# Two-layer forward pass: gated recurrent mixers, dense FFN, top-2 routed experts

A Trainium2 kernel in raw Bass, and a series of changes to it. Each change is traced through the code, then its result is given.

The kernel carries 512 tokens of width 1024 in `RES` through two layers: a gated recurrent mixer with a dense FFN, then a mixer with an eight-expert top-2 mixture. SP streams weight units into `raw`, ScalarE and VectorE split them into `whi` and `wlo`, and TensorE multiplies the split weights by split activations in `XN` into `PS`. The norms ahead of each mixer and FFN run block by block: squares on ScalarE, means and scaling on VectorE, the power on Pool, then transposes on TensorE. Pool also zero-fills and scatters the token lists in `l_rows`, and stores expert results to `y_rows`. All order between engines and DMAs comes from counted semaphores held in `s`, and several views of `OV` share bytes at different phases.

## The inputs

The reference program's inputs, by name, type and shape:

~~~text
x: float32 [1, 512, 1024]
norm_mix_g: float32 [2, 1024]
w_in: float32 [2, 1024, 2560]
conv_a_w: float32 [2, 3, 512]
conv_a_b: float32 [2, 512]
conv_b_w: float32 [2, 4, 512]
conv_b_b: float32 [2, 512]
lru_w_r: float32 [2, 8, 64, 64]
lru_b_r: float32 [2, 512]
lru_w_i: float32 [2, 8, 64, 64]
lru_b_i: float32 [2, 512]
lru_lambda: float32 [2, 512]
mix_out_g: float32 [2, 1024]
w_out: float32 [2, 1024, 1024]
norm_ffn_g: float32 [2, 1024]
ffn_w1: float32 [1, 1024, 3072]
ffn_w3: float32 [1, 1024, 3072]
ffn_w2: float32 [1, 3072, 1024]
router_w: float32 [1, 1024, 8]
expert_w1: float32 [1, 8, 1024, 3584]
expert_w3: float32 [1, 8, 1024, 3584]
expert_w2: float32 [1, 8, 3584, 1024]
final_g: float32 [1024]
~~~

## The kernel

This version passes the check below. Parts that the changes do not touch are left out, as marked.

~~~python
from contextlib import ExitStack
import concourse.bass as bass
from concourse import mybir
P = 128
F32 = mybir.dt.float32
F32R = mybir.dt.float32r
U32 = mybir.dt.uint32
I32 = mybir.dt.int32
ALU = mybir.AluOpType
ACT = mybir.ActivationFunctionType
AX = mybir.AxisListType.X
D = 1024
T = 512
KD = D // P
TB = T // P
LAYERS = 2
DC = 512
JT = DC // P
E = 8
EPS = 1e-6
RAW, CONV = 3, 6
UNIT = 2048
MIX_UNITS = 14
SECTIONS = (3, 4, 2, 0, 1)
OUT_ORDER = (0, 2, 3, 1)
FFN_G, MOE_G = 3072 // 256, 3584 // 256
HALF = T // 2
WIN = 176
EXT = WIN - P
GROUP = 512
GROUPS = 3584 // GROUP
UNITS = 6 * GROUPS
LEAD = 5
MORE = (2 * T - 1) // WIN
DEEP = (T - 1) // WIN
VIS = E + MORE + 1
F0 = 2
FFN_BASE = MIX_UNITS
MIX1_BASE = FFN_BASE + 2 * 3 * FFN_G
MOE_BASE = MIX1_BASE + MIX_UNITS
MOE_F = F0 + 2 * 2 * FFN_G
BIG = 3.0e38
assert EXT <= P // 2
assert UNITS % CONV == 0 and CONV % RAW == 0 and CONV == 6
C_CAW, C_CAB, C_CBW, C_CBB, C_BR, C_BI, C_LAM, C_MG, C_END = 0, 24, 32, 64, 72, 80, 88, 96, 112
C_HBR, C_HBI, C_SP2 = 0, 8, 16
def build_program(nc, x, norm_mix_g, w_in, conv_a_w, conv_a_b, conv_b_w, conv_b_b, lru_w_r, lru_b_r,
                  lru_w_i, lru_b_i, lru_lambda, mix_out_g, w_out, norm_ffn_g, ffn_w1, ffn_w3, ffn_w2,
                  router_w, expert_w1, expert_w3, expert_w2, final_g, out):
    with ExitStack() as ctx:
        def sb(name, shape, dt):
            return ctx.enter_context(nc.sbuf_tensor(name, shape, dt))
        def sem(name):
            return ctx.enter_context(nc.semaphore(name))
# ... lines 55 to 57 left out
        XN = sb("XN", [P, 2, KD, T], F32R)
        RES = sb("RES", [P, TB, D], F32)
        OV = sb("OV", [P, 8192], F32)
# ... lines 61 to 67 left out
        RW = sb("RW", [P, KD, 2 * E], F32R)
        SM = sb("SM", [P, 64], F32)
# ... lines 70 to 77 left out
        PS = ctx.enter_context(nc.psum_tensor("PS", [P, 8, 512], F32))
        mhalf, eps1, tiny, warm = (small[:, i:i + 1] for i in range(4))
        Y = OV[:, 0:4096].rearrange("p (t n) -> p t n", t=KD)
# ... lines 81 to 83 left out
        BD = OV[:, 7168:8192].rearrange("p (g j n) -> p g j n", g=2, j=JT)
# ... lines 85 to 90 left out
        XF = XN.rearrange("p a k n -> p (a k n)")
        XX = XF[:, 0:2 * KD * WIN].rearrange("p (a k n) -> p a k n", a=2, k=KD)
        hidH, hidL, hidE = (XF[:, 3 * D + GROUP * i:3 * D + GROUP * i + GROUP] for i in range(3))
        hidH3, hidL3, hidE3 = (v.rearrange("p (t n) -> p t n", n=P) for v in (hidH, hidL, hidE))
        c1, s1, sl, c3, hm = (OV[:, 512 * i:512 * i + 512].rearrange("p (b n) -> p b n", b=2) for i in range(5))
        gath = OV[:, 2560:4608].rearrange("p (b n) -> p b n", b=2)
        yt = OV[:, 4608:6656].rearrange("p (b n) -> p b n", b=2)
        c1c = OV[:, 0:2048].rearrange("p (b n) -> p b n", b=2)
        sA, hM = (OV[:, GROUP * i:GROUP * i + GROUP] for i in range(2))
        low, up1, hv = (OV[:, 4 * WIN * i:4 * WIN * (i + 1)].rearrange("p (t n) -> p t n", n=WIN) for i in range(3))
        gF = OV[:, 7168:8192]
        rt = [OV[:, 6656 + 32 * i:6688 + 32 * i] for i in range(16)]
        r3 = [v.rearrange("p (b e) -> p b e", b=TB) for v in rt]
        eio = r3[15]
        vec = rt[14]
        m1, i1, m2, i2, gd, zero8 = (vec[:, a:b] for a, b in ((0, 4), (4, 8), (8, 12), (12, 16), (16, 20), (24, 32)))
        extra, cum, cumx, cbase = (rt[12][:, 8 * i:8 * i + 8] for i in range(4))
        pre = OV[:, 6848:6888]
        pos = OV[:, 6912:6952]
        lamw = OV[:, 6656:6784]
        LT = OV[:, 5632:6144]
        S0 = OV[:, 4608:4608 + TB * WIN].rearrange("p (b n) -> p b n", b=TB)
        slots, tokf = OV[:, 5376:5376 + WIN], OV[:, 5568:5568 + TB]
        praw = OV[:, 6784:6848].rearrange("p (k e) -> p k e", k=KD)
        e_T = PS[:, 2:4, :].rearrange("p a (k n) -> p (a k) n", n=P)
        x_tok = nc.dram_tensor("x_tok", [T, D], F32)
        y_rows = nc.dram_tensor("y_rows", [VIS * WIN, D], F32)
        l_rows = nc.dram_tensor("l_rows", [WIN * VIS, 1], U32)
        names = """small_ok x0 x1 x2 x3 raw00 raw01 raw10 raw11 raw20 raw21 prm_in bd_in gB0_in gB_in gF_in rw_in
          const_ok bd_zero step prm_T prm_ok lam_exp sp_ok rw_hi rw_ok warm_up
          ss_done mean_done rs_done xt_done xT_done xhi_done xlo_done x_stored
          hi_done lo_done z_done xc_ready gr_used gc_used xa_used gate_done tr_done ti_done T_done S_done
          yout_done sq_done stat_done rt_done yn_done yhi_done ylo_done wout_done res_done
          w1_done w3_done w2_done c1_done s1_done sl_done c3_done s3_done hm_done hh_done hl_done
          hid_zero unit_used up_half a_free h_done T_ready hid_hi hid_ok w1_low w1_sum w1_silu w3_low w3_sum
          y_part y_evac gath_in gT_done ghi_done glo_done y_stored
          log_done log_sb log_T first_sel first_list gd_ok gate_exp sel_ok pos_done addr_ok list_zero zero_out list_out lists_in idx_ok turns sizes_ok table_ok
          fin0 fin1 fin2 fin3 fin_acc fin_ready out_done""".split()
        s = {n: sem(n) for n in names}
        def lanes(v):
            return v.rearrange("(k p) n -> p k n", p=P)
# ... lines 132 to 135 left out
        base_of = (0, MIX1_BASE)
        def x_home(n):
            q, b = n // TB, n % TB
            if q == 0:
                return x4[:, b, :]
            return xa[:, b, :] if q == 2 and b < 2 else xt[:, b % 2, :]
        def x_banks(n):
            b = n % 2
            return slice(2 * b, 2 * b + 2) if n // 2 == TB else slice(4 + 2 * b, 6 + 2 * b)
# ... lines 145 to 152 left out
        Y_TILES = ((4, 5, 0, 1), (6, 7, 2, 3))
        OUT_TILES = (0, 1, 4, 5, 6, 7, 2, 3)
        done_at = {t: i for i, t in enumerate(Y_TILES[0] + Y_TILES[1])}
        def half(h):
            return slice(h * UNIT // 2, (h + 1) * UNIT // 2)
        def pair(p):
            return slice(2 * p, 2 * p + 2)
        def bank(i):
            return 2 * (i % 2)
        def stat_banks(p):
            return slice(4, 6) if p == 3 else slice(6, 8)
        def mix_gate(eng, l, i):
            if i >= CONV:
                eng.wait_ge(s["z_done"], 10 * l + i - CONV + 1)
            elif l > 0:
                for n in ("w1_done", "w3_done", "w2_done"):
                    eng.wait_ge(s[n], MOE_F)
        def group_gate(eng, part, f, df):
            eng.wait_ge(s[("w1_done", "w3_done", "w2_done")[part]], df + (f - 2))
        def unit_free(eng, du, n):
            eng.wait_ge(s["unit_used"], du + (n + 1))
# ... lines 174 to 191 left out
        def _(sp):
            def load(u0, du, src, parts):
                for h in range(2):
                    if not (isinstance(du, int) and u0 + du < RAW):
                        sp.wait_ge(s["lo_done"], du * 2 + (2 * (u0 - RAW) + h + 1))
                    sp.dma_start(raw[:, u0 % RAW, half(h)].rearrange("p (a b) -> p a b", a=parts // 2),
                                 src[:, h * parts // 2:(h + 1) * parts // 2, :]).then_inc(s[f"raw{u0 % RAW}{h}"], 16)
            for b in range(TB):
                sp.dma_start(RES[:, b, :], x[0, b * P:(b + 1) * P, :]).then_inc(s[f"x{b}"], 16)
                if b == 1:
                    sp.dma_start(gB, norm_mix_g[0].partition_broadcast(P)).then_inc(s["gB0_in"], 16)
            def mixer_units(l):
                for i in range(10):
                    if l == 0 and i == 2:
                        for v, c in rows:
                            sp.dma_start(prow[c:c + v.shape[0], :], v).then_inc(s["prm_in"], 16)
                        sp.dma_start(praw, router_w[0].rearrange("(k p) e -> p k e", p=P)).then_inc(s["rw_in"], 16)
                    c = SECTIONS[i % 5] * DC + (i // 5) * 256
                    load(base_of[l] + i, 0, win_v[l][:, :, c:c + 256], KD)
                for i, o in enumerate(OUT_ORDER):
                    load(base_of[l] + 10 + i, 0, wout_v[l][:, 2 * o:2 * o + 2, :], 2)
            def group(u0, du, g, a1, a3, a2):
                load(u0, du, a1(bass.ds(g * 256, 256)), KD)
                load(u0 + 1, du, a3(bass.ds(g * 256, 256)), KD)
                load(u0 + 2, du, a2(bass.ds(g * 2, 2)), 2)
            def expert(i, e):
                def up_units(v, n0, g, du):
                    for q in range(2):
                        load(MOE_BASE + n0 + q, du,
                             v[:, bass.ds(e, 1), 4 * q:4 * q + 4, bass.ds(g * GROUP, GROUP)]
                             .rearrange("p e k n -> p (e k) n"), 4)
                def down_units(n0, g, du):
                    for q in range(2):
                        load(MOE_BASE + n0 + q, du,
                             e2_v[:, bass.ds(e, 1), bass.ds(g * 4 + 2 * q, 2), :]
                             .rearrange("p e k n -> p (e k) n"), 2)
# ... lines 228 to 254 left out
            for b in range(TB):
                sp.wait_ge(s["fin_ready"], b + 1)
                sp.dma_start(out[0, b * P:(b + 1) * P, :], RES[:, b, :]).then_inc(s["out_done"], 16)
            sp.wait_ge(s["out_done"], 16 * TB)
        @block.scalar
        def _(act):
            act.wait_ge(s["small_ok"], 3)
            act.activation(warm, mhalf, ACT.Square).then_inc(s["warm_up"], 1)
            for n in ("c1_done", "sl_done", "c3_done", "hh_done"):
                act.sem_inc(s[n], F0)
            act.sem_inc(s["a_free"], 1)
            def split(u0, du, q, halves=(0, 1)):
                r = u0 % RAW
                for h in halves:
                    act.wait_ge(s[f"raw{r}{h}"], q * 16 + 16 * (u0 // RAW + 1))
                    act.activation(whi[:, u0 % CONV, half(h)], raw[:, r, half(h)],
                                   ACT.Copy).then_inc(s["hi_done"], 1)
            def mix_split(l, i):
                mix_gate(act, l, i)
                split(base_of[l] + i, 0, 0)
            def squares(n, scratch):
                if n >= 2:
                    act.wait_ge(s["ss_done"], n - 1)
                act.activation(scratch, RES[:, n % TB, :], ACT.Square,
                               accum_out=SM[:, n:n + 1]).then_inc(s["ss_done"], 1)
            def x_hi(n):
                b = n % TB
                act.wait_ge(s["xT_done"], n + 1)
                src = PS[:, x_banks(n), :].rearrange("p a (k n) -> p (a k) n", n=P)
                act.activation(XN[:, 0, :, b * P:(b + 1) * P], src, ACT.Copy).then_inc(s["xhi_done"], 1)
            def start_norm():
                for b in range(TB):
                    act.wait_ge(s[f"x{b}"], 16)
                    squares(b, PS[:, 2 * (b % 2):2 * (b % 2) + 2, :].rearrange("p a n -> p (a n)"))
                for h in range(2):
                    x_hi(h)
                    split(0, 0, 0, (h,))
# ... lines 292 to 294 left out
            def second_norm():
                x_hi(2 * TB)
                x_hi(2 * TB + 1)
                for b in (2, 3):
                    act.wait_ge(s["y_evac"], b + 1)
                    squares(2 * TB + b, junk[:, b % 2, :])
                x_hi(2 * TB + 2)
                x_hi(2 * TB + 3)
            def norm(q, ready):
                for b in range(TB):
                    act.wait_ge(*ready(b))
                    squares(q * TB + b, junk[:, b % 2, :])
                    for n in ((), (), (0, 1), (2,))[b]:
                        x_hi(q * TB + n)
                if q == 1:
                    act.wait_ge(s["wout_done"], TB)
                    split(FFN_BASE + 2, 0, 0)
                    act.activation(warm, mhalf, ACT.Silu).then_inc(s["warm_up"], 1)
                x_hi(q * TB + TB - 1)
            def lru(l, jj, c):
# ... lines 315 to 329 left out
            def pair_squares(l, p):
                act.wait_ge(s["yout_done"], 8 * l + 2 * p + 2)
                if l + p:
                    act.wait_ge(s["stat_done"], 4 * l + p)
                t = Y_TILES[p // 2][2 * (p % 2)]
                act.activation(sq, Y[:, t:t + 2, :], ACT.Square).then_inc(s["sq_done"], 1)
            def pair_root(l, p):
                act.wait_ge(s["stat_done"], 4 * l + p + 1)
                v = PS[:, stat_banks(p), :]
                act.activation(v, v, ACT.Sqrt, bias=eps1).then_inc(s["rt_done"], 1)
            def y_hi(l, t):
                act.wait_ge(s["yn_done"], 8 * l + done_at[t] + 1)
                act.activation(XN[:, 0, t, :], Y[:, t, :], ACT.Copy).then_inc(s["yhi_done"], 1)
            def mixer(l):
                for jj in range(2):
# ... lines 345 to 357 left out
                    act.activation(Y[:, 2 * jj:2 * jj + 2, :], PS[:, b:b + 2, :],
                                   ACT.Copy).then_inc(s["gc_used"], 1)
                    mix_split(l, 8 + 5 * jj)
                    lru(l, jj, 1)
# ... lines 362 to 377 left out
            def hidden(u0, du, q, f0, df, n):
                def ahead(i, k):
                    unit, h = (3 * i + k) // 2, (3 * i + k) % 2
                    group_gate(act, unit % 3, f0 + 2 + 2 * (unit // 3), df)
                    split(u0 + unit, du, q, (h,))
                for i in range(4):
                    b, f = i % 2, f0 + i
                    act.wait_ge(s["w1_done"], df + (f + 1))
                    act.activation(c1[:, b, 0:n], PS[:, b, n:2 * n], ACT.Copy).then_inc(s["c1_done"], 1)
                    ahead(i, 0)
                    act.wait_ge(s["s1_done"], df + (f + 1))
                    act.activation(sl[:, b, 0:n], s1[:, b, 0:n], ACT.Silu).then_inc(s["sl_done"], 1)
                    act.wait_ge(s["w3_done"], df + (f + 1))
                    act.activation(c3[:, b, 0:n], PS[:, 2 + b, n:2 * n], ACT.Copy).then_inc(s["c3_done"], 1)
                    ahead(i, 1)
                    act.wait_ge(s["hm_done"], df + (f + 1))
                    act.wait_ge(s["w2_done"], df + (f - 1))
                    act.activation(hid[:, b, 0:n], hm[:, b, 0:n], ACT.Copy).then_inc(s["hh_done"], 1)
                    ahead(i, 2)
            def x_split(i):
                act.wait_ge(s["gT_done"], i * 2 + 1)
                for b in range(2):
                    act.activation(XX[:, 0, 4 * b:4 * b + 4, 0:P], PS[:, b, :].rearrange("p (k n) -> p k n", n=P),
                                   ACT.Copy).then_inc(s["ghi_done"], 1)
            def x_split_ext(i):
                act.wait_ge(s["gT_done"], i * 2 + 2)
                act.activation(XX[:, 0, :, P:WIN], e_T[:, :, 0:EXT], ACT.Copy).then_inc(s["ghi_done"], 1)
            def m_split(i, g, *ns):
                du = i * UNITS + g * 6
                for n in ns:
                    unit_free(act, du, n)
                    split(MOE_BASE + n, du, i * (UNITS // RAW) + g * 2)
            def silu(i, g, n):
                act.wait_ge(s["unit_used"], i * UNITS + g * 6 + (CONV + n))
                act.wait_ge(s["h_done"], i * GROUPS + g + 1)
                act.activation(sA, PS[:, 0, :], ACT.Silu).then_inc(s["a_free"], 1)
            def hidden_hi(i, g, bk):
                act.wait_ge(s["T_ready"], i * GROUPS + g + 1)
                act.activation(hidH, PS[:, bk, :], ACT.Copy).then_inc(s["hid_hi"], 1)
            def low_columns(i, g, u, part):
                for p in range(2):
                    if p == 0:
                        act.wait_ge(s["up_half"], i * (2 * GROUPS) + g * 2 + (part + 1))
                    else:
                        act.wait_ge(s["unit_used"], i * UNITS + g * 6 + (CONV + u))
                    act.activation(low[:, pair(p), :], PS[:, pair(p), WIN:2 * WIN],
                                   ACT.Copy).then_inc(s[("w1_low", "w3_low")[part]], 1)
            def heavy_silu(i, g):
                for p in range(2):
                    act.wait_ge(s["w1_sum"], i * (2 * GROUPS) + g * 2 + (p + 1))
                    act.activation(up1[:, pair(p), :], up1[:, pair(p), :], ACT.Silu).then_inc(s["w1_silu"], 1)
            def heavy_hi(i, g, used):
                act.wait_ge(s["h_done"], i * GROUPS + g + 2)
                act.wait_ge(s["unit_used"], i * UNITS + g * 6 + (CONV + used))
                act.activation(hidH3, hv[:, :, 0:P], ACT.Copy)
                act.activation(hidE3[:, :, 0:EXT], hv[:, :, P:WIN], ACT.Copy).then_inc(s["hid_hi"], 1)
# ... lines 434 to 471 left out
            def visit(i, ext):
# ... lines 473 to 478 left out
                m_split(i, GROUPS - 1, 7, 8, 9, 10)
                act.wait_ge(s["unit_used"], i * UNITS + (CONV + UNITS))
                act.wait_ge(s["y_stored"], i * 32 + 16)
                if ext:
                    act.activation(yt[0:EXT, 1, :].rearrange("p (a n) -> p a n", a=2), PS[64:64 + EXT, 6:8, :],
                                   ACT.Copy).then_inc(s["y_part"], 1)
                else:
                    act.sem_inc(s["y_part"], 1)
                act.activation(yt[:, 0, :].rearrange("p (a n) -> p a n", a=2), PS[:, 4:6, :],
                               ACT.Copy).then_inc(s["y_evac"], 1)
            for l in range(LAYERS):
                if l == 0:
# ... lines 491 to 499 left out
                if l == 0:
                    act.wait_ge(s["rw_in"], 16)
                    act.activation(RW[:, :, 0:E], praw, ACT.Copy).then_inc(s["rw_hi"], 1)
                    act.wait_ge(s["sp_ok"], 1)
                mixer(l)
# ... lines 505 to 508 left out
                if l:
                    act.wait_ge(s["wout_done"], 2 * TB)
                    for a, b in ((0, TB - 1), (TB - 1, TB)):
                        act.wait_ge(s["log_done"], b)
                        act.activation(LT[0:E, a * P:b * P], PS[0:E, a // 3, a * P:b * P], ACT.Copy).then_inc(s["log_sb"], 1)
                    for i in range(2, LEAD):
                        split(nxt + i, 0, 0)
# ... lines 516 to 531 left out
            for t in range(4):
                act.activation(hidE3[:, t, :], ident[:, :], ACT.Copy).then_inc(s["hid_zero"], 1)
            act.wait_ge(s["hid_zero"], 4)
            first_windows(act, visit)
# ... lines 536 to 540 left out
        def _(dve):
# ... lines 542 to 546 left out
            def step(ins):
                steps[0] += 1
                ins.then_inc(s["step"], 1)
                dve.wait_ge(s["step"], steps[0])
            def split(u0, du, halves=(0, 1)):
                w = u0 % CONV
                for h in halves:
                    dve.wait_ge(s["hi_done"], du * 2 + (2 * u0 + h + 1))
                    dve.tensor_tensor(wlo[:, w, half(h)], raw[:, u0 % RAW, half(h)], whi[:, w, half(h)].bitcast(F32),
                                      ALU.subtract).then_inc(s["lo_done"], 1)
            def mix_split(l, i):
                mix_gate(dve, l, i)
                split(base_of[l] + i, 0)
            def mean(n):
                dve.wait_ge(s["ss_done"], n + 1)
                dve.tensor_scalar(SM[:, 20 + n:21 + n], SM[:, n:n + 1], 1.0 / D, EPS, ALU.mult,
                                  ALU.add).then_inc(s["mean_done"], 1)
            def x_lo(n):
                b = n % TB
                dve.wait_ge(s["xhi_done"], n + 1)
                src = PS[:, x_banks(n), :].rearrange("p a (k n) -> p (a k) n", n=P)
                cols = slice(b * P, (b + 1) * P)
                dve.tensor_tensor(XN[:, 1, :, cols], src, XN[:, 0, :, cols].bitcast(F32),
                                  ALU.subtract).then_inc(s["xlo_done"], 1)
            def scaled(n):
                dve.wait_ge(s["rs_done"], n + 1)
                dve.scalar_tensor_tensor(x_home(n), RES[:, n % TB, :], SM[:, 40 + n:41 + n], gB, ALU.mult,
                                         ALU.mult).then_inc(s["xt_done"], 1)
            def start_norm():
                mean(0)
                dve.wait_ge(s["gB0_in"], 16)
                scaled(0)
                for n in (1, 2):
# ... lines 580 to 586 left out
                split(1, 0)
                x_lo(2)
                x_lo(3)
            def second_norm():
                for b in (2, 3):
                    mean(2 * TB + b)
                    scaled(2 * TB + b)
                x_lo(2 * TB + 2)
                x_lo(2 * TB + 3)
            def norm(q, add):
                for b in range(TB):
                    n = q * TB + b
                    if add:
                        add(b)
                    mean(n)
                    if b == 0:
                        dve.wait_ge(s["gB_in"], 16 * q)
                    if b >= 2:
                        dve.wait_ge(s["xT_done"], n - 1)
                        if q == 3:
                            dve.wait_ge(s["x_stored"], 16 * (b - 1))
                    scaled(n)
                    for m in ((), (), (0, 1), (2,))[b]:
                        x_lo(q * TB + m)
                if q == 1:
                    split(FFN_BASE + 2, 0)
                x_lo(q * TB + TB - 1)
# ... lines 614 to 647 left out
            def y_lo(l, t):
                dve.wait_ge(s["yhi_done"], 8 * l + OUT_TILES.index(t) + 1)
                dve.tensor_tensor(XN[:, 1, t, :], Y[:, t, :], XN[:, 0, t, :].bitcast(F32),
                                  ALU.subtract).then_inc(s["ylo_done"], 1)
            def mixer(l):
                for jj in range(2):
# ... lines 654 to 661 left out
                    if l + jj == 0:
# ... lines 663 to 665 left out
                        dve.tensor_tensor(RW[:, :, E:2 * E], praw, RW[:, :, 0:E].bitcast(F32),
                                          ALU.subtract).then_inc(s["rw_ok"], 1)
                    mix_split(l, 6 + 5 * jj)
                    if jj:
# ... lines 670 to 702 left out
            def add_mixer(l):
                def add(b):
                    dve.wait_ge(s["wout_done"], TB * l + b + 1)
                    p = 2 * (b % 2)
                    dve.tensor_tensor(RES[:, b, :].rearrange("p (a n) -> p a n", a=2),
                                      RES[:, b, :].rearrange("p (a n) -> p a n", a=2), PS[:, p:p + 2, :],
                                      ALU.add).then_inc(s["res_done"], 1)
                return add
            def hidden(u0, du, f0, df, n):
                def ahead(i, k):
                    unit, h = (3 * i + k) // 2, (3 * i + k) % 2
                    group_gate(dve, unit % 3, f0 + 2 + 2 * (unit // 3), df)
                    split(u0 + unit, du, (h,))
# ... lines 716 to 733 left out
            def x_split(i):
                for b in range(2):
                    dve.wait_ge(s["ghi_done"], i * 3 + (b + 1))
                    k = slice(4 * b, 4 * b + 4)
                    dve.tensor_tensor(XX[:, 1, k, 0:P], PS[:, b, :].rearrange("p (k n) -> p k n", n=P),
                                      XX[:, 0, k, 0:P].bitcast(F32), ALU.subtract).then_inc(s["glo_done"], 1)
            def x_split_ext(i):
                dve.wait_ge(s["ghi_done"], i * 3 + 3)
                dve.tensor_tensor(XX[:, 1, :, P:WIN], e_T[:, :, 0:EXT], XX[:, 0, :, P:WIN].bitcast(F32),
                                  ALU.subtract).then_inc(s["glo_done"], 1)
            def m_split(i, g, *ns):
                du = i * UNITS + g * 6
                for n in ns:
                    unit_free(dve, du, n)
                    split(MOE_BASE + n, du)
            def gated(i, g, n):
                t = i * GROUPS + g
                dve.wait_ge(s["unit_used"], i * UNITS + g * 6 + (CONV + n))
                dve.wait_ge(s["a_free"], t + 2)
                dve.tensor_tensor(hM, PS[:, 2, :], sA, ALU.mult).then_inc(s["h_done"], 1)
            def hidden_lo(i, g, bk):
                dve.wait_ge(s["hid_hi"], i * GROUPS + g + 1)
                dve.tensor_tensor(hidL, PS[:, bk, :], hidH.bitcast(F32), ALU.subtract).then_inc(s["hid_ok"], 1)
# ... lines 757 to 765 left out
            def heavy_lo(i, g):
                dve.wait_ge(s["hid_hi"], i * GROUPS + g + 1)
                dve.tensor_tensor(hidL3, hv[:, :, 0:P], hidH3.bitcast(F32), ALU.subtract)
                dve.tensor_tensor(hidE3[:, :, 64:64 + EXT], hv[:, :, P:WIN], hidE3[:, :, 0:EXT].bitcast(F32),
                                  ALU.subtract).then_inc(s["hid_ok"], 1)
# ... lines 771 to 874 left out
            def each(v):
                return v.unsqueeze(2).broadcast_to([P, TB, E])
            def every(v):
                return v.unsqueeze(1).broadcast_to([P, TB, E])
            L = PS[:, 2, 0:TB * E].rearrange("p (b e) -> p b e", b=TB)
# ... lines 880 to 882 left out
            def pick(v, m, i, mask):
                step(dve.tensor_reduce(m, v, AX, ALU.max))
                step(dve.tensor_tensor(eq, v, each(m), ALU.is_equal))
                step(dve.scalar_tensor_tensor(eq, eio, -float(E), eq, ALU.add, ALU.mult))
                step(dve.tensor_reduce(i, eq, AX, ALU.min))
                step(dve.scalar_tensor_tensor(mask, eio, -float(E), each(i), ALU.add, ALU.is_equal))
# ... lines 889 to 964 left out
            further_windows(dve, visit, True)
            dve.wait_ge(s["gF_in"], 16)
            def add_experts(b):
                g1, g2 = (OV[:, D * (j % 7):D * (j % 7) + D] for j in (2 * b, 2 * b + 1))
                dve.wait_ge(s[f"fin{b}"], 32)
                step(dve.scalar_tensor_tensor(RES[:, b, :], g1, gates[:, 0, b:b + 1], RES[:, b, :], ALU.mult, ALU.add))
                dve.scalar_tensor_tensor(RES[:, b, :], g2, gates[:, 1, b:b + 1], RES[:, b, :], ALU.mult,
                                         ALU.add).then_inc(s["fin_acc"], 1)
            def finish(b):
                n = 4 * TB + b
                dve.wait_ge(s["rs_done"], n + 1)
                dve.scalar_tensor_tensor(RES[:, b, :], RES[:, b, :], SM[:, 40 + n:41 + n], gF, ALU.mult,
                                         ALU.mult).then_inc(s["fin_ready"], 1)
# ... lines 978 to 987 left out
        def _(pool):
            def rsqrt(n):
                pool.wait_ge(s["mean_done"], n + 1)
                pool.tensor_tensor(SM[:, 40 + n:41 + n], SM[:, 20 + n:21 + n], mhalf, ALU.pow).then_inc(s["rs_done"], 1)
            def gain(q, g):
                pool.dma_start(gB, g.partition_broadcast(P)).then_inc(s["gB_in"], 16)
            def gate_weights(l):
                for n, w in enumerate((lru_w_r, lru_w_i)):
                    v = w[l].rearrange("(j two) d e -> two d j e", two=2)
                    for h in range(2):
                        pool.dma_start(BD[64 * h:64 * h + 64, n, :, 64 * h:64 * h + 64], v[h]).then_inc(s["bd_in"], 16)
            k = [0]
            def made(ins):
                k[0] += 1
                ins.then_inc(s["bd_zero"], 1)
            pool.memset(mhalf, -0.5).then_inc(s["small_ok"], 1)
            pool.memset(eps1, EPS).then_inc(s["small_ok"], 1)
            pool.memset(tiny, 1e-30).then_inc(s["small_ok"], 1)
            made(pool.memset(ident[:, :], 0.0))
            made(pool.memset(tri[:, :], 1.0))
# ... lines 1008 to 1022 left out
            pool.sem_inc(s["const_ok"], 1)
            pool.wait_ge(s["small_ok"], 3)
            for n in range(TB):
                rsqrt(n)
            gate_weights(0)
            pool.wait_ge(s["yout_done"], 6)
            gain(1, norm_ffn_g[0])
            for n in range(TB, 2 * TB):
                rsqrt(n)
            pool.wait_ge(s["w1_done"], F0 + 1)
            pool.memset(gath[:, 0, :], 0.0).then_inc(s["list_zero"], 1)
            pool.wait_ge(s["list_zero"], 1)
            y_v = y_rows[:, :].rearrange("(s v) n -> s v n", v=VIS)
            l_v = l_rows[:, :].rearrange("(s v) one -> s (v one)", v=VIS)
            blocks = ((0, P), (P, WIN))
            zeros = gath[:, 0:1, :]
            n_zero = 16 * (2 * (VIS - E) + 1)
            for j in range(VIS - E):
                pool.wait_ge(s["w1_done"], F0 + 4 * (j + 1))
                pool.dma_start(y_v[0:P, E + j:E + j + 1, :], zeros).then_inc(s["list_out" if j else "y_stored"], 16)
                pool.dma_start(y_v[P:WIN, E + j:E + j + 1, :], zeros[0:WIN - P]).then_inc(s["list_out"], 16)
            for a, b in blocks:
                pool.dma_start(l_v[a:b, :], gath[0:b - a, 0, 0:VIS].bitcast(U32)).then_inc(s["list_out"], 16)
            pool.wait_ge(s["xt_done"], 8)
            gain(2, norm_mix_g[1])
            pool.wait_ge(s["gate_done"], 4)
            gate_weights(1)
            pool.wait_ge(s["y_stored"], 16)
            pool.wait_ge(s["list_out"], n_zero)
            pool.sem_inc(s["zero_out"], 1)
            for n in range(2 * TB, 3 * TB):
                rsqrt(n)
            pool.wait_ge(s["gate_done"], 8)
            pool.dma_start(gF, final_g.partition_broadcast(P)).then_inc(s["gF_in"], 16)
            pool.wait_ge(s["yout_done"], 14)
            gain(3, norm_ffn_g[1])
            pool.wait_ge(s["yout_done"], 16)
            pool.iota(eio, pattern=[[0, TB], [1, E]], base=0, channel_multiplier=0,
# ... lines 1061 to 1065 left out
            for b in range(TB + 1):
                if b < TB:
                    rsqrt(3 * TB + b)
                if b:
                    if b >= 2:
                        pool.wait_ge(s["x_stored"], 16 * (b - 1))
                    pool.wait_ge(s["xt_done"], 3 * TB + b)
                    pool.dma_start(x_tok[(b - 1) * P:b * P, :], xt[:, (b - 1) % 2, :]).then_inc(s["x_stored"], 16)
            def held(semaphore, value):
                pool.wait_ge(semaphore, value)
                pool.sem_inc(s["turns"], 1)
# ... lines 1077 to 1086 left out
            def visit(i):
                gather(i + 1)
                held(s["y_evac"], i * 2 + 6)
                for n, (a, b) in enumerate(blocks):
                    pool.dma_start(y_v[a:b, bass.ds(i, 1), :].rearrange("s v n -> s (v n)"),
                                   yt[0:b - a, n, :]).then_inc(s["y_stored"], 16)
                held(s["y_stored"], i * 32 + 48)
                held(s["gath_in"], i * 32 + 64)
            pool.wait_ge(s["x_stored"], 16 * TB)
            gather(0, first=True)
            pool.wait_ge(s["addr_ok"], 1)
            for n in range(2):
                for b in range(TB):
                    pool.indirect_dma_start(l_rows[:, :], bass.IndirectOffsetOnAxis(addr[:, n, b:b + 1], 0),
                                            tok[:, b:b + 1], None).then_inc(s["list_out"], 16)
            pool.wait_ge(s["list_out"], n_zero + 16 * 2 * TB)
            for n, (a, b) in enumerate(blocks):
                pool.dma_start(lists[0:b - a, n, :], l_v[a:b, :]).then_inc(s["lists_in"], 16)
            pool.wait_ge(s["lists_in"], 32)
            with pool.Fori(0, E) as v:
                visit(v)
            further_windows(pool, visit)
            n_more = pool.value_load(table[0:1, 7:8], min_val=0, max_val=MORE)
            held(s["gT_done"], n_more * 2 + (2 * E + 2))
            for b in range(TB):
# ... lines 1112 to 1121 left out
        def _(pe):
            for n in ("w1_done", "w3_done", "w2_done"):
                pe.sem_inc(s[n], F0)
            pe.sem_inc(s["unit_used"], CONV)
            def mm(out_, lhsT, rhs, start, stop):
                return pe.matmul(out_, lhsT, rhs, start=start, stop=stop, skip_group_check=True)
            def x_T(q, b):
                n = q * TB + b
                if q == 2 and b < 2:
                    pe.wait_ge(s["s1_done"], MOE_F)
                    pe.wait_ge(s["s3_done"], MOE_F)
                elif q == 2:
                    pe.wait_ge(s["y_evac"], b + 1)
                elif b >= 2:
                    pe.wait_ge(s["xlo_done"], n - 1)
                elif q == 0:
                    pe.wait_ge(s["const_ok"], 1)
                else:
                    pe.wait_ge(s["yn_done"], 4 * q + 4)
                pe.wait_ge(s["xt_done"], n + 1)
                for k in range(KD):
                    ins = pe.transpose(PS[:, x_banks(n).start + k // 4, (k % 4) * P:(k % 4 + 1) * P],
                                       x_home(n)[:, k * P:(k + 1) * P], ident[:, :])
                ins.then_inc(s["xT_done"], 1)
            def z_tile(l, i, c, n0=0, n1=T):
                w = (base_of[l] + i) % CONV
                o = PS[:, bank(i) + c, n0:n1]
                for k in range(KD):
                    if c == 0 and n0 == 0 and k % 4 == 0:
                        pe.wait_ge(s["lo_done"], 2 * (base_of[l] + i) + 1 + k // 4)
                    a = slice(k * 256 + c * P, k * 256 + c * P + P)
                    mm(o, whi[:, w, a], XN[:, 0, k, n0:n1], k == 0, False)
# ... lines 1154 to 1157 left out
            def z_waits(l, i):
                if i >= 2:
                    jj, sec = (i - 2) // 5, (i - 2) % 5
                    used, v = (("xc_ready", 4 * l + 2 * jj + 2), ("gr_used", 2 * l + jj + 1),
                               ("gc_used", 2 * l + jj + 1), ("xa_used", 2 * l + jj + 1),
                               ("yout_done", 8 * l + 4 * jj + 4))[sec]
                    pe.wait_ge(s[used], v)
            def gate_mm(l, jj, c):
# ... lines 1166 to 1168 left out
                if j == 0:
                    pe.wait_ge(s["bd_in"], 64 * (l + 1))
                else:
                    pe.wait_ge(s["ti_done"], m)
                mm(PS[:, 4, :], BD[:, 0, j, :], xc[:, c, :], True, True)
                mm(PS[:, 5, :], BD[:, 1, j, :], xc[:, c, :], True, True).then_inc(s["gate_done"], 1)
            def stat(l, p):
                pe.wait_ge(s["sq_done"], 4 * l + p + 1)
                if p == 3:
                    pe.wait_ge(s["ti_done"], 4 * l + 4)
                elif p:
                    pe.wait_ge(s["yn_done"], 8 * l + 2 * p)
                for c in range(2):
                    ins = mm(PS[:, stat_banks(p).start + c, :], groups[:, :], sq[:, c, :], True, True)
                ins.then_inc(s["stat_done"], 1)
            def router(b):
                pe.wait_ge(s["xlo_done"], 3 * TB + b + 1)
                cols = slice(b * P, b * P + P)
                for k in range(KD):
                    mm(PS[0:E, b // 3, cols], RW[:, k, 0:E], XN[:, 0, k, cols], k == 0, False)
                    mm(PS[0:E, b // 3, cols], RW[:, k, E:2 * E], XN[:, 0, k, cols], False, False)
                    ins = mm(PS[0:E, b // 3, cols], RW[:, k, 0:E], XN[:, 1, k, cols], False, k == KD - 1)
                ins.then_inc(s["log_done"], 1)
            def mixer(l):
                if l == 0:
                    x_T(0, 0)
                    x_T(0, 1)
                    pe.wait_ge(s["ss_done"], TB)
                pe.wait_ge(s["xlo_done"], 8 * l + 2)
                z_tile(l, 0, 0, 0, HALF)
                if l == 0:
# ... lines 1200 to 1205 left out
                else:
                    pe.wait_ge(s["prm_in"], 128)
                    pe.wait_ge(s["xlo_done"], 3)
                    pe.transpose(PS[:, 4, 0:C_END], prow[0:C_END, :],
                                 ident[0:C_END, 0:C_END]).then_inc(s["prm_T"], 1)
                z_tile(l, 1, 1, 0, HALF)
                pe.wait_ge(s["xlo_done"], 8 * l + 4)
                for i in range(10):
                    if i < 2:
# ... lines 1215 to 1230 left out
                for b, places in ((0, range(4)), (1, range(4)), (0, (4, 5)), (1, (4, 5)), (0, (6, 7)), (1, (6, 7)),
                                  (2, range(8)), (3, range(8))):
                    if places[0] == 0:
                        if b == 0:
                            pe.wait_ge(s["xa_used"], 2 * l + 2)
                        elif b == 1:
                            pe.wait_ge(s["yout_done"], 8 * l + 8)
                        else:
                            pe.wait_ge(s["res_done"], 4 * l + b - 1)
                    cols = slice(b * P, b * P + P)
                    for pos in places:
                        t = OUT_TILES[pos]
                        if b == 0:
                            pe.wait_ge(s["ylo_done"], 8 * l + pos + 1)
                            pe.wait_ge(s["lo_done"], 2 * (base_of[l] + 10 + pos // 2 + 1))
                        w = (base_of[l] + 10 + pos // 2) % CONV
                        for xs, ws in ((0, whi), (0, wlo), (1, whi)):
                            for h in range(2):
                                a = (pos % 2) * D + h * 512
                                ins = mm(PS[:, 2 * (b % 2) + h, :], XN[:, xs, t, cols], ws[:, w, a:a + 512],
# ... lines 1251 to 1253 left out
                    if places[-1] == 7:
                        ins.then_inc(s["wout_done"], 1)
                        for n in ((), (), (0, 1), (2,))[b]:
                            x_T(2 * l + 1, n)
                if l:
                    pe.wait_ge(s["rw_ok"], 1)
                    pe.wait_ge(s["res_done"], 2 * TB - 1)
                    router(0)
                    router(1)
# ... lines 1263 to 1293 left out
            def channel_mixer(u0, du, f0, df, tiles, n, xo, free, between=None, early=None):
# ... lines 1295 to 1299 left out
                if early:
                    pe.wait_ge(s["xlo_done"], 8)
                if free is not None:
                    pe.wait_ge(s["y_evac"], free)
# ... lines 1304 to 1315 left out
            def gT(i):
                pe.wait_ge(s["gath_in"], i * 32 + 32)
                for k in range(KD):
                    ins = pe.transpose(PS[:, k // 4, (k % 4) * P:(k % 4 + 1) * P],
                                       gath[:, 0, k * P:(k + 1) * P], ident[:, :])
                ins.then_inc(s["gT_done"], 1)
            def gT_ext():
                for k in range(KD):
                    ins = pe.transpose(PS[:, 2 + k // 4, (k % 4) * P:(k % 4 + 1) * P],
                                       gath[:, 1, k * P:(k + 1) * P], ident[:, :])
                ins.then_inc(s["gT_done"], 1)
# ... lines 1327 to 1375 left out
            def group_down(i, g, ext):
                with pe.If(g < 2):
                    pe.wait_ge(s["y_evac"], i * 2 + 4)
                    m_down(i, g, 2, True, False, ext)
                with pe.Else():
                    m_down(i, g, 2, False, False, ext)
            def m_T(i, g, bk):
                pe.wait_ge(s["h_done"], i * GROUPS + g + 2)
                for t in range(4):
                    ins = pe.transpose(PS[:, bk, t * P:(t + 1) * P], hM[:, t * P:(t + 1) * P], ident[:, :])
                ins.then_inc(s["T_ready"], 1)
# ... lines 1387 to 1427 left out
            def visit(i, ext):
                if ext:
                    heavy(i)
                else:
                    light(i)
# ... lines 1433 to 1435 left out
            def last_turns():
                x_T(2, 0)
                x_T(2, 1)
# ... lines 1439 to 1462 left out
_INS = ["x", "norm_mix_g", "w_in", "conv_a_w", "conv_a_b", "conv_b_w", "conv_b_b", "lru_w_r", "lru_b_r",
        "lru_w_i", "lru_b_i", "lru_lambda", "mix_out_g", "w_out", "norm_ffn_g", "ffn_w1", "ffn_w3", "ffn_w2",
        "router_w", "expert_w1", "expert_w3", "expert_w2", "final_g"]
def kernel(**inputs):
# ... lines 1467 to 1471 left out
    for name in _INS:
        a = np.ascontiguousarray(inputs[name])
        arrays[f"in_{name}"] = a
        args.append(nc.dram_tensor(f"in_{name}", a.shape, mybir.dt.from_np(a.dtype), kind="ExternalInput").ap())
    args.append(nc.dram_tensor("out_0", (1, T, D), F32, kind="ExternalOutput").ap())
# ... lines 1477 to 1480 left out
~~~

## The check

Each version is built for the chip and then run in the instruction-level simulator with its race detector on. The run must end, and the outputs must be finite and agree with the reference within bounds. A version can fail by a data race (a PSUM bank conflict among them), a semaphore race, a deadlock, NaN or inf, wrong values, a read of memory that it has not written, or a refusal by the build. The simulator fills memory that was never written with NaN and refuses most reads of bytes that still belong to an earlier tile.

## Change 1, to the kernel above

This one passes the check and is taken as given; a later change starts from it.

~~~diff
--- before.py
+++ after.py
@@ -593,6 +593,29 @@
                     scaled(2 * TB + b)
                 x_lo(2 * TB + 2)
                 x_lo(2 * TB + 3)
+            def last_block():
+                b, n = TB - 1, 4 * TB - 1
+                for h in range(2):
+                    c = slice(512 * h, 512 * h + 512)
+                    if h:
+                        dve.wait_ge(s["wout_done"], 2 * TB)
+                    else:
+                        dve.wait_ge(s["last_wout"], 1)
+                    dve.tensor_tensor(RES[:, b, c], RES[:, b, c], PS[:, 2 + h, :],
+                                      ALU.add).then_inc(s["res_done" if h else "last_add"], 1)
+                dve.wait_ge(s["last_ss"], 1)
+                step(dve.tensor_scalar(SM[:, 61:62], SM[:, n:n + 1], 1.0 / D, EPS, ALU.mult, ALU.add))
+                dve.wait_ge(s["ss_done"], n + 1)
+                dve.scalar_tensor_tensor(SM[:, 20 + n:21 + n], SM[:, 60:61], 1.0 / D, SM[:, 61:62], ALU.mult,
+                                         ALU.add).then_inc(s["mean_done"], 1)
+                dve.wait_ge(s["xT_done"], n - 1)
+                dve.wait_ge(s["x_stored"], 16 * (TB - 2))
+                dve.wait_ge(s["rs_done"], n + 1)
+                for h in range(2):
+                    c = slice(512 * h, 512 * h + 512)
+                    dve.scalar_tensor_tensor(x_home(n)[:, c], RES[:, b, c], SM[:, 40 + n:41 + n], gB[:, c], ALU.mult,
+                                             ALU.mult).then_inc(s["xt_done" if h else "last_xt"], 1)
+                x_lo(n - 1)
             def norm(q, add):
                 for b in range(TB):
                     n = q * TB + b
~~~

## Change 2, on top of change 1

~~~diff
--- before.py
+++ after.py
@@ -116,7 +116,7 @@
         x_tok = nc.dram_tensor("x_tok", [T, D], F32)
         y_rows = nc.dram_tensor("y_rows", [VIS * WIN, D], F32)
         l_rows = nc.dram_tensor("l_rows", [WIN * VIS, 1], U32)
-        names = """small_ok x0 x1 x2 x3 raw00 raw01 raw10 raw11 raw20 raw21 prm_in bd_in gB0_in gB_in gF_in rw_in
+        names = """last_wout last_add last_ss last_xt last_T last_hi last_lo small_ok x0 x1 x2 x3 raw00 raw01 raw10 raw11 raw20 raw21 prm_in bd_in gB0_in gB_in gF_in rw_in
           const_ok bd_zero step prm_T prm_ok lam_exp sp_ok rw_hi rw_ok warm_up
           ss_done mean_done rs_done xt_done xT_done xhi_done xlo_done x_stored
           hi_done lo_done z_done xc_ready gr_used gc_used xa_used gate_done tr_done ti_done T_done S_done
@@ -277,8 +277,27 @@
                     act.wait_ge(s["ss_done"], n - 1)
                 act.activation(scratch, RES[:, n % TB, :], ACT.Square,
                                accum_out=SM[:, n:n + 1]).then_inc(s["ss_done"], 1)
+            def last_squares():
+                n = 4 * TB - 1
+                scratch = junk[:, 1, :]
+                act.wait_ge(s["ss_done"], n)
+                act.activation(scratch[:, 0:512], RES[:, TB - 1, 0:512], ACT.Square,
+                               accum_out=SM[:, n:n + 1]).then_inc(s["last_ss"], 1)
+                act.wait_ge(s["res_done"], 2 * TB)
+                act.activation(scratch[:, 512:1024], RES[:, TB - 1, 512:1024], ACT.Square,
+                               accum_out=SM[:, 60:61]).then_inc(s["ss_done"], 1)
             def x_hi(n):
                 b = n % TB
+                if n == 4 * TB - 1:
+                    for h in range(2):
+                        if h:
+                            act.wait_ge(s["xT_done"], n + 1)
+                        else:
+                            act.wait_ge(s["last_T"], 1)
+                        act.activation(XN[:, 0, 4 * h:4 * h + 4, b * P:(b + 1) * P],
+                                       PS[:, 6 + h, :].rearrange("p (k n) -> p k n", n=P),
+                                       ACT.Copy).then_inc(s["xhi_done" if h else "last_hi"], 1)
+                    return
                 act.wait_ge(s["xT_done"], n + 1)
                 src = PS[:, x_banks(n), :].rearrange("p a (k n) -> p (a k) n", n=P)
                 act.activation(XN[:, 0, :, b * P:(b + 1) * P], src, ACT.Copy).then_inc(s["xhi_done"], 1)
@@ -302,6 +321,11 @@
                 x_hi(2 * TB + 3)
             def norm(q, ready):
                 for b in range(TB):
+                    if q == 3 and b == TB - 1:
+                        act.wait_ge(s["last_add"], 1)
+                        last_squares()
+                        x_hi(q * TB + 2)
+                        continue
                     act.wait_ge(*ready(b))
                     squares(q * TB + b, junk[:, b % 2, :])
                     for n in ((), (), (0, 1), (2,))[b]:
@@ -563,6 +587,17 @@
                                   ALU.add).then_inc(s["mean_done"], 1)
             def x_lo(n):
                 b = n % TB
+                if n == 4 * TB - 1:
+                    for h in range(2):
+                        if h:
+                            dve.wait_ge(s["xhi_done"], n + 1)
+                        else:
+                            dve.wait_ge(s["last_hi"], 1)
+                        o = slice(4 * h, 4 * h + 4), slice(b * P, (b + 1) * P)
+                        dve.tensor_tensor(XN[:, 1, o[0], o[1]], PS[:, 6 + h, :].rearrange("p (k n) -> p k n", n=P),
+                                          XN[:, 0, o[0], o[1]].bitcast(F32),
+                                          ALU.subtract).then_inc(s["xlo_done" if h else "last_lo"], 1)
+                    return
                 dve.wait_ge(s["xhi_done"], n + 1)
                 src = PS[:, x_banks(n), :].rearrange("p a (k n) -> p (a k) n", n=P)
                 cols = slice(b * P, (b + 1) * P)
@@ -619,6 +654,9 @@
             def norm(q, add):
                 for b in range(TB):
                     n = q * TB + b
+                    if q == 3 and b == TB - 1:
+                        last_block()
+                        continue
                     if add:
                         add(b)
                     mean(n)
@@ -1161,8 +1199,15 @@
                     pe.wait_ge(s["const_ok"], 1)
                 else:
                     pe.wait_ge(s["yn_done"], 4 * q + 4)
-                pe.wait_ge(s["xt_done"], n + 1)
+                if n != 4 * TB - 1:
+                    pe.wait_ge(s["xt_done"], n + 1)
                 for k in range(KD):
+                    if n == 4 * TB - 1 and k % 4 == 0:
+                        if k:
+                            ins.then_inc(s["last_T"], 1)
+                            pe.wait_ge(s["xt_done"], n + 1)
+                        else:
+                            pe.wait_ge(s["last_xt"], 1)
                     ins = pe.transpose(PS[:, x_banks(n).start + k // 4, (k % 4) * P:(k % 4 + 1) * P],
                                        x_home(n)[:, k * P:(k + 1) * P], ident[:, :])
                 ins.then_inc(s["xT_done"], 1)
@@ -1261,6 +1306,17 @@
                         else:
                             pe.wait_ge(s["res_done"], 4 * l + b - 1)
                     cols = slice(b * P, b * P + P)
+                    if l and b == TB - 1:
+                        for h in range(2):
+                            for pos in places:
+                                w = (base_of[l] + 10 + pos // 2) % CONV
+                                for xs, ws in ((0, whi), (0, wlo), (1, whi)):
+                                    a = (pos % 2) * D + h * 512
+                                    ins = mm(PS[:, 2 + h, :], XN[:, xs, OUT_TILES[pos], cols], ws[:, w, a:a + 512],
+                                             pos == 0 and xs == 0 and ws is whi, pos == 7 and xs == 1)
+                            ins.then_inc(s["last_wout" if h == 0 else "wout_done"], 1)
+                        x_T(2 * l + 1, 2)
+                        continue
                     for pos in places:
                         t = OUT_TILES[pos]
                         if b == 0:
~~~

The change routes the last block of the second layer's FFN norm through half-width steps on three engines, joined by new `last_*` semaphores. Two things are to be checked: whether each half of `PS`, `RES`, `xt` and `XN` is complete before the engine released by its semaphore reads it, and whether `SM[:, 60:61]` and `SM[:, 61:62]` are free and combine into the full-row mean.

For `n` = 15, TensorE ends the eight `pos` steps into bank 2 with `last_wout` and those into bank 3 with `wout_done` at 8. VectorE adds each half to `RES` behind its own signal, reading bank 2 while TensorE fills bank 3. ScalarE squares the first half after `last_add` and the second after `res_done` at 8. The two writes of `xt[:, 1, :]` wait for `xT_done` 14 and `x_stored` 32, which cover block 13's use of it; `last_xt` and `xt_done` 16 then release four transposes each, into banks 6 and 7. `last_T` and `xT_done` gate the halves of `x_hi`, and `last_hi` and `xhi_done` those of `x_lo`. The output matmuls that read the same `XN` columns precede these transposes on TensorE, whose matmuls finish in program order.

`SM` has 64 columns. Sums, means and roots use `n`, `20 + n` and `40 + n` with `n` up to 19, so 60 and 61 are free. `step` completes column 61 as the first sum / D + EPS; after `ss_done` 16, column 60 / D is added to it. That is the full-row mean plus EPS, and `mean_done` reaches 16.

Verdict: it passes the check.

Result: the version passed the check.

## Change 3, to the kernel above

~~~diff
--- before.py
+++ after.py
@@ -1048,7 +1048,7 @@
             pool.wait_ge(s["gate_done"], 4)
             gate_weights(1)
             pool.wait_ge(s["y_stored"], 16)
-            pool.wait_ge(s["list_out"], n_zero)
+            pool.wait_ge(s["list_out"], 48)
             pool.sem_inc(s["zero_out"], 1)
             for n in range(2 * TB, 3 * TB):
                 rsqrt(n)
~~~

The change lowers the `list_out` threshold that precedes the increment of `zero_out` from `n_zero` to 48, with the zero-fill loop unchanged. Two things are to be checked: whether `list_out` at 48 and `y_stored` at 16 together imply that every DMA reading `gath` has finished, and whether the zero writes to `l_rows` and `y_rows` are complete before later work touches those rows.

All of the zero-fill is issued before the changed wait. On `list_out` the loop puts one DMA at `j` = 0 and two at each of `j` = 1 to 5, which is 11, and the two `l_rows` fills make 13: a full count of 208. `y_stored` at 16 covers only the first DMA of `j` = 0. The waits in between, on `xt_done` and `gate_done`, count none of these DMAs.

The threshold 48 is three DMAs' worth out of thirteen that share one semaphore. The Trainium skill's DMA page says that engines finish independently and that an intermediate value does not tell which bytes have landed. The 48 can come from the early fills, from later ones or from parts of many, so the wait names no definite set. Pool can then raise `zero_out` while later fills still read `gath[:, 0, :]`.

The printed lines hold no other `list_out` wait between the scatters into `l_rows` and the zero writes of those rows; the scatters lie further down Pool's queue, and the wait itself is met first. The `y_rows` fills are still covered by the later wait for 208 + 128.

Verdict: it fails with a semaphore race.

Result: the version failed with a semaphore race.

~~~text
SemaphoreRace: Pool (I-4413) waits for semaphore $199 list_out >= 48, which can be met by Pool (I-4386) (incremented it to 16), Pool (I-4388) (incremented it to 32), Pool (I-4389) (incremented it to 48) and also by Pool (I-4401) (incremented it to 176), Pool (I-4402) (incremented it to 192), Pool (I-4403) (incremented it to 208): on hardware the wait may pass after either.
~~~

## Change 4, on top of change 2

~~~diff
--- before.py
+++ after.py
@@ -1250,9 +1250,14 @@
                     ins = mm(PS[:, stat_banks(p).start + c, :], groups[:, :], sq[:, c, :], True, True)
                 ins.then_inc(s["stat_done"], 1)
             def router(b):
-                pe.wait_ge(s["xlo_done"], 3 * TB + b + 1)
+                if b < TB - 1:
+                    pe.wait_ge(s["xlo_done"], 3 * TB + b + 1)
                 cols = slice(b * P, b * P + P)
                 for k in range(KD):
+                    if b == TB - 1 and k == 0:
+                        pe.wait_ge(s["last_lo"], 1)
+                    elif b == TB - 1 and k == 4:
+                        pe.wait_ge(s["xlo_done"], 4 * TB)
                     mm(PS[0:E, b // 3, cols], RW[:, k, 0:E], XN[:, 0, k, cols], k == 0, False)
                     mm(PS[0:E, b // 3, cols], RW[:, k, E:2 * E], XN[:, 0, k, cols], False, False)
                     ins = mm(PS[0:E, b // 3, cols], RW[:, k, 0:E], XN[:, 1, k, cols], False, k == KD - 1)
~~~

The change makes `router` for the last block wait on `last_lo` before its first four `k` steps and on `xlo_done` before the rest. Two things are to be checked: whether `last_lo` implies that both planes of `XN` are written for `k` 0 to 3 in that block's columns, and whether bank 1 of `PS` has no outstanding reader when these matmuls start.

In `x_lo` for `n` = 15, VectorE waits for `last_hi`, computes plane 1 of `XN` for `k` 0 to 3 in columns 384 to 511, and raises `last_lo` on that instruction. `last_hi` is raised by ScalarE's copy of plane 0 over the same `k` and columns. So `last_lo` at 1 implies both planes for the first four steps. The other four stand behind `xlo_done` at `4 * TB` = 16, raised by the second half after `xhi_done` 16. Both signals come from the one `x_lo` call whose end the version it starts from awaited before `k` = 0, so the earlier release adds no circle.

`b // 3` is 1 only for block 3, so these matmuls write bank 1 alone. Its previous user is output block 2, in banks 0 and 1, read by the add that brings `res_done` to 7. ScalarE waits for `res_done` 8 in `last_squares` before `x_hi` can raise `last_hi`, so that read precedes `last_lo`. Blocks 12 to 15 transpose into banks 4 to 7, and the first logits copy reads bank 0. No reader of bank 1 is left, and a pause before `k` = 4 leaves the sum in place.

Verdict: it passes the check.

Result: the version passed the check.
